# A change to a kernel

A Trainium2 kernel in raw Bass. Each change is traced through the code before it is run; then its result is given, and at the end why.

## The inputs

From the reference program:

~~~python
D_MODEL = 1024
BATCH = 1
SEQ = 256
DEPTH = 1
N_MEM = 256
ATTN_HEADS = 8
ATTN_HEAD_DIM = D_MODEL // 16
DILATED_PATTERNS = ((128, 1), (512, 4), (2048, 16))
RET_HEADS = 4
RET_QK_DIM = D_MODEL // 16
RET_V_DIM = D_MODEL // 8
RET_CHUNK = 128
RET_BASE_EXP = 5
ATTN_WIDTH = ATTN_HEADS * ATTN_HEAD_DIM
RET_QK_WIDTH = RET_HEADS * RET_QK_DIM
RET_V_WIDTH = RET_HEADS * RET_V_DIM
MIX_WIDTH = ATTN_WIDTH + RET_V_WIDTH
IN_PROJ_COLS = 3 * ATTN_WIDTH + 2 * RET_QK_WIDTH + 2 * RET_V_WIDTH
MEM_HEADS = 4
MEM_HEAD_DIM = D_MODEL // MEM_HEADS
N_GROUPS = 4
EXPERTS_PER_GROUP = 8
N_EXPERTS = N_GROUPS * EXPERTS_PER_GROUP
EXPERT_TOP_K = 2
EXPERT_FF = D_MODEL // 2
MOE_BLOCK = 128
NORM_EPS = 1e-6
GN_EPS = 1e-5
NEG_INF = -1e30
DEPTH_2 = 2
HEAD_DIM = 64
BLK = 128
GRID_W = 64
WIN_HEADS = 4
WIN_KV_HEADS = 2
WINDOW = 128
MLA_HEADS = 4
MLA_Q_RANK = 256
MLA_KV_RANK = 128
MLA_NOPE = 64
MLA_ROPE = 32
MLA_V = 64
AX_HEADS = 4
AX_KV_HEADS = 2
DIFF_HEADS = 4
DIFF_QK = 32
def setup_inputs(seed=0):
    out = dict(first_inputs(seed))
    for name, value in second_inputs(seed + 1).items():
        if name != "x":
            out[name + "_2"] = value
    return out
def setup_inputs(seed=0):
    import zlib
    import numpy as np
    out = dict(_drawn_inputs(seed))
    spreads = {}
    factors = {'attn_q_norm_w': 2.729,
     'mem_q_norm_w': 3.449,
     'mem_k_norm_w': 3.367,
     'win_sink_2': 8.0,
     'mla_q_norm_2': 8.0,
     'mla_kv_norm_2': 8.0,
     'ax_q_norm_2': 8.0,
     'ax_k_norm_2': 8.0,
     'diff_subln_2': 8.0}
    for name, (base, spread) in spreads.items():
        noise = np.random.default_rng([zlib.crc32(name.encode()), seed]).standard_normal(out[name].shape)
        drawn = base * np.exp(spread * noise) if base else spread * noise
        out[name] = jnp.asarray(drawn.astype(out[name].dtype))
    for name, factor in factors.items():
        out[name] = (out[name] * factor).astype(out[name].dtype)
    return out
~~~

## The kernel

This version passes the check below. Parts that the changes do not touch are left out, as marked.

~~~python
from contextlib import ExitStack
import numpy as np
import concourse.bass as bass
from concourse import mybir
F32 = mybir.dt.float32
F32R = mybir.dt.float32r
I32 = mybir.dt.int32
ALU = mybir.AluOpType
ACT = mybir.ActivationFunctionType
X = mybir.AxisListType.X
P = 128
S = 256
NT = S // P
D = 1024
KD = D // P
CH = 2048
# ... lines 17 to 20 left out
MH, MD = 4, 256
PROJ1 = 3 * AH * AD + 2 * RH * 64 + 2 * RH * RV
NE, EG, NG = 32, 8, 4
FE = 512
CAP = 32
TEAM = P // CAP
TEAMS = NE // TEAM
# ... lines 28 to 30 left out
DFF = 2816
FT = DFF // P
FTW = 3 * D
# ... lines 34 to 41 left out
N_CONST = 9
LROW = 384 + 4 + 128 + 2
DENSE1, DENSE2 = 32, 14
# ... lines 45 to 48 left out
def bc(ap, n):
    return ap.unsqueeze(len(ap.shape)).to_broadcast(list(ap.shape) + [n])
class Steps:
    def __init__(self, eng, sem):
        self.eng, self.sem, self.n, self.base = eng, sem, 0, 0
    def then(self, ins):
        ins.then_inc(self.sem, 1)
        self.n += 1
        return ins
    def sync(self):
        self.eng.wait_ge(self.sem, self.base + self.n)
    def link(self, ins):
        self.then(ins)
        self.sync()
# ... lines 63 to 65 left out
def build(nc, d_x, d_mem, d_w1, d_we, d_wf, d_w2, d_cT1, d_row1, d_wr, d_cT2, d_row2, d_ln, d_tab, d_bias, d_out):
    ctx = ExitStack()
    with ctx:
# ... lines 69 to 82 left out
        ident = sb("ident", [P, P])
        before = sb("before", [P, P])
# ... lines 85 to 103 left out
        xTh = at("xTh", xT_at, [P, KD, S], F32R)
# ... lines 105 to 107 left out
        proj = at("proj", work, [P, NT, PROJ1])
        xn = at("xn", work, [P, NT, D])
        mq = at("mq", work + 8192, [P, NT, D])
# ... lines 111 to 113 left out
        mv = at("mv", work + 45056, [P, NT, D])
        cat = at("cat", work + 53248, [P, NT, D])
        memt = at("memt", work + 53248, [P, NT, D])
        mk = at("mk", work + 53248, [P, NT, D])
        tmp = at("tmp", work + 61440, [P, D])
# ... lines 119 to 132 left out
        wh = [at(f"wh{i}", work + i * 4 * FTW, [P, FTW], F32R) for i in range(2)]
        wl = [at(f"wl{i}", work + (2 + i) * 4 * FTW, [P, FTW], F32R) for i in range(2)]
        xh = at("xh", work + 16 * FTW, [P, KD, S], F32R)
        xl = at("xl", work + 16 * FTW + 8192, [P, KD, S], F32R)
# ... lines 137 to 141 left out
        proj2 = at("proj2", work, [P, NT, PROJ2])
# ... lines 143 to 151 left out
        bank = [ctx.enter_context(nc.psum_tensor(f"bank{i}", [P, 512], F32)) for i in range(8)]
        def sem(name):
            return ctx.enter_context(nc.semaphore(name))
        first_in = sem("first_in")
        consts_in = sem("consts_in")
# ... lines 157 to 168 left out
        d_used = sem("d_used")
# ... lines 170 to 172 left out
        sumsq = sem("sumsq")
        var_ok = sem("var_ok")
        pow_ok = sem("pow_ok")
        pool_step = sem("pool_step")
        xn_ok = sem("xn_ok")
        t_src = sem("t_src")
        t_ps = sem("t_ps")
        t_out = sem("t_out")
        den_a = sem("den_a")
# ... lines 182 to 210 left out
        m_yA = sem("m_yA")
        m_yV = sem("m_yV")
# ... lines 213 to 218 stand in the diff
        wl_ok = sem("wl_ok")
        f_gu = sem("f_gu")
        f_sg = sem("f_sg")
        f_h = sem("f_h")
        f_dn = sem("f_dn")
# ... lines 224 to 235 left out
        ss, rs = small[:, 0:2], small[:, 4:6]
        ssq = small[:, 8:40].rearrange("p (t h) -> p t h", t=NT)
        rsq = small[:, 40:72].rearrange("p (t h) -> p t h", t=NT)
# ... lines 239 to 249 left out
        def tok(i):
            return slice(i * P, (i + 1) * P)
# ... lines 252 to 286 left out
        for h in range(4):
# ... lines 288 to 291 left out
            units2.append(Unit([q], [k], [proj2[:, t, c:c + 64] for t in range(NT)], 64 ** -0.5,
                               cat2[:, :, 512 + h * 64:512 + (h + 1) * 64]))
        for h in range(BH):
            q, _ = head_rows(qkT2, 10 + h, 0, BQ)
            _, k = head_rows(qkT2, 14 + h, 0, BQ)
            units2.append(Unit([q], [k], [vm[:, t, h, :] for t in range(NT)], BQ ** -0.5,
# ... lines 298 to 304 stand in the diff
            return range(v * FTW // CH, ((v + 1) * FTW - 1) // CH + 1)
        last_tile = {v % FSLOTS: v for v in range(FT)}
        D_AT = 9
        e_slot = [(DENSE1 + j) % SLOTS1 for j in range(SLOTS1)] + list(range(SLOTS1, SLOTS))
        dense_slot = [(D_AT + c) % SLOTS for c in range(DENSE2)]
        last_dense = {s: c for c, s in enumerate(dense_slot)}
        class Run:
            def __init__(self, slots, lands, parts, highs, used, high, low_v, low_p, t, th):
                self.slots, self.lands, self.parts, self.highs = slots, lands, parts, highs
                self.used, self.high, self.low_v, self.low_p, self.t, self.th = used, high, low_v, low_p, t, th
            def width(self, c):
# ... lines 316 to 318 left out
        def run1(r):
            first = [0, 8, 20, 24, 28]
# ... lines 321 to 325 left out
        runs1 = [run1(r) for r in range(5)]
        def run2(l, r):
            chunks = [range(0, PART2[3]), range(PART2[4], DENSE2)][r]
            land = [dense_ready(l, c) for c in chunks]
            done = l * (DENSE2 - 1) + DENSE1 + r * PART2[3]
            low_v = l * (DENSE2 - 5) + (DENSE1 - 10 + r * (PART2[3] - 2))
            return Run([s for s, _ in land], [v for _, v in land], [[(4, D), (8, D), (9, W3)], [(4, D)]][r], high2,
                       l * DENSE2 + (DENSE1 + chunks[0]), done, low_v, l * 4 + (10 + 2 * r),
                       l * T2 + (T1 + [4, 19][r]), l * 8 + (20 + 4 * r))
        def act_high(act, run, c):
# ... lines 336 to 341 stand in the diff
            eng.wait_ge(dh_ok, run.high + (c + 1))
            n, s = run.width(c), run.slots[c]
            eng.tensor_tensor(slot_r[s][:, 0:n], slot[s][:, 0:n], run.highs[c % 2][:, 0:n].bitcast(F32),
                              ALU.subtract).then_inc(dlp_ok if c < 2 else dlv_ok, 1)
        def act_high_T(act, run, weights=None):
            for j in range(4):
                act.wait_ge(t_ps, run.t + (j + 1))
                if weights is None:
                    ins = act.activation(xTh[:, 2 * j:2 * j + 2].rearrange("p k s -> p (k s)"), bank[4 + j][:], ACT.Copy)
                else:
                    for b in range(2):
                        k = 2 * j + b
                        ins = act.activation(xTh[:, k], bank[4 + j][:, b * S:(b + 1) * S], ACT.Copy,
                                             scale=weights[:, k:k + 1])
                ins.then_inc(th_ok, 1)
        def dve_low_T(dve, run, dst, weights=None):
# ... lines 358 to 375 left out
        def inverse_root(pool, dst):
            half = minus_half[:, 0:1]
            for _ in range(len(dst.shape) - 2):
                half = half.unsqueeze(1)
            pool.tensor_tensor(dst, dst, half.to_broadcast(list(dst.shape)), ALU.pow).then_inc(pow_ok, 1)
        LAST = {}
        for n_c, (e, c) in enumerate(TEAM_CHUNKS):
            LAST[e, "u" if c < 4 else "d"] = n_c + 1
        def load_turns(eng):
# ... lines 385 to 392 stand in the diff
                    ins = pe.matmul(bank[0][:, i * 64:i * 64 + NG + NE], xT[:, k, tok(i)], wr[:, k],
                                    start=(k == 0), stop=(k == KD - 1))
# ... lines 395 to 401 left out
            last = load_turns(pe)
# ... lines 403 to 467 left out
        def act_moe(act, st):
            act.wait_ge(r_ok, 1)
            act.activation(gs[:, 0:10], gs[:, 0:10], ACT.Exp).then_inc(r_ex, 1)
            last = load_turns(act)
# ... lines 472 to 495 left out
        def dve_moe(dve, st):
            dve_T(dve, xT, KD, 34, colw[:, 8])
            el, em, key = route[:, 0], route[:, 1], route[:, 2]
            first, second = route[:, 3], route[:, 4]
# ... lines 500 to 546 left out
            last = load_turns(dve)
# ... lines 548 to 586 left out
            ins.then_inc(x_ok, 1)
# ... lines 588 to 597 left out
        def layer_loads(sp):
            for p in range(2):
                sp.sem_inc(f_land[p], 16)
            with sp.Fori(0, LAYERS) as l:
                for f in range(2):
                    g = l * 2 + f
                    def tile(v, p):
                        sp.wait_ge(f_land[p], (g * (FT // 2) + v // 2 + 1) * 16)
                        sp.dma_start(ring[:, bass.ds(ring_tile(v), FTW)], d_wf[g * FT + v]).then_inc(f_land[p], 16)
                    for v in range(FSLOTS):
                        if f == 0:
                            sp.wait_ge(wl_ok, g * FFN_W + (2 * last_tile[v] + 2))
                        else:
                            sp.wait_ge(d_used, l * DENSE2 + (DENSE1 + 1 + max(last_dense[s] for s in chunks_in(v))))
                        tile(v, v % 2)
                    with sp.Fori(FSLOTS // 2, FT // 2) as i:
                        for p in range(2):
                            sp.wait_ge(wl_ok, g * FFN_W + i * 4 + (2 * p + FFN_W + 2 - 2 * FSLOTS))
                            sp.wait_ge(f_land[p], (g * (FT // 2) + i + 1) * 16)
                            sp.dma_start(ring[:, bass.ds(ring_tile(i * 2 + p), FTW)],
                                         d_wf[g * FT + i * 2 + p]).then_inc(f_land[p], 16)
                    if f == 0:
                        for c in range(DENSE2):
                            s = dense_slot[c]
                            if c < SLOTS:
                                sp.wait_ge(wl_ok, g * FFN_W + (FFN_W + 2 * max(last_tile[q] for q in tiles_in(s)) + 2))
# ... lines 624 to 640 stand in the diff
            if f == 0:
# ... lines 642 to 648 stand in the diff
            pe.wait_ge(t_out, tb + 4)
            def up(t, p):
                pe.wait_ge(wl_ok, g * FFN_W + t * 2 + (FFN_W + 1))
                for m in range(2):
                    for k in range(KD):
                        cols = slice(k * 2 * P + m * P, k * 2 * P + (m + 1) * P)
                        for n, (w, v) in enumerate(((wh, xh), (wh, xl), (wl, xh))):
# ... lines 656 to 662 stand in the diff
                    for v, w in ((hh, wh), (hl, wh), (hh, wl)):
                        for c in range(2):
# ... lines 665 to 670 stand in the diff
                for p in range(2):
                    up(i * 2 + (p + 1), 1 - p)
# ... lines 673 to 679 stand in the diff
            for j in range(4):
                act.wait_ge(t_ps, tb + (j + 1))
                act.activation(xh[:, 2 * j:2 * j + 2].rearrange("p k s -> p (k s)"), bank[4 + j][:], ACT.Copy)\
# ... lines 683 to 685 left out
            def high(t, p, down):
                cols = slice(2 * D, FTW) if down else slice(0, 2 * D)
                n = cols.stop - cols.start
                act.activation(wh[p][:, cols], ring[:, bass.ds(ring_tile(t) + cols.start, n)], ACT.Copy).then_inc(wh_ok, 1)
            def landed(t, half, p):
                act.wait_ge(f_land[p], (g * (FT // 2) + half + 2) * 16)
            def silu(t, p):
                act.wait_ge(f_gu, g * FT + t + 1)
                act.activation(sg[:, p], bank[4 + p][:, 0:S], ACT.Silu).then_inc(f_sg, 1)
            def down_free(t):
                act.wait_ge(f_dn, g * (FT + 1) + t + 1)
# ... lines 697 to 712 left out
        def dve_ffn(dve, st, l, f):
            g = l * 2 + f
            tb = l * T2 + (T1 + (0 if f == 0 else T2 - 4))
            for j in range(4):
                dve.wait_ge(t_ps, tb + (j + 1))
# ... lines 718 to 721 left out
            def low(t, half, p, down):
                cols = slice(2 * D, FTW) if down else slice(0, 2 * D)
                n = cols.stop - cols.start
                dve.wait_ge(wh_ok, g * FFN_W + t * 2 + (2 if down else 1))
                dve.tensor_tensor(wl[p][:, cols], ring[:, bass.ds(ring_tile(t) + cols.start, n)],
                                  wh[p][:, cols].bitcast(F32), ALU.subtract).then_inc(wl_ok, 1)
            def hidden(t, p):
                dve.wait_ge(f_sg, g * FT + t + 1)
                dve.tensor_tensor(hf[:, p], sg[:, p], bank[4 + p][:, S:2 * S], ALU.mult).then_inc(f_hv, 1)
                dve.wait_ge(f_hv, (g * FT + t) * 2 + 1)
                dve.tensor_copy(hh[p][:], hf[:, p]).then_inc(f_hv, 1)
                dve.wait_ge(f_hv, (g * FT + t) * 2 + 2)
# ... lines 734 to 737 left out
            st.then(dve.tensor_scalar(x[:], x[:], ALPHA, None, ALU.mult))
            with dve.Fori(0, FT // 2 - 1) as i:
                for p in range(2):
                    hidden(i * 2 + p, p)
                    low(i * 2 + (p + 1), 0, 1 - p, True)
                    low(i * 2 + (p + 2), 0, p, False)
# ... lines 744 to 761 stand in the diff
            st.then(dve.tensor_copy(nrd[:, 0, 0:1], bn[:, 0, 0, 0:1]))
            for i in range(NT):
                st.then(dve.bn_aggr(mean[:, i], bn[:, i].rearrange("p c k -> p (c k)")))
            st.sync()
            dve.tensor_scalar(rs, mean[:, :, 1], 1.0, EPS2, ALU.mult, ALU.add).then_inc(var_ok, 1)
            dve.wait_ge(ln_in, (l * 3 + n + 1) * 16)
            for i in range(NT):
                st.then(dve.scalar_tensor_tensor(x[:, i], x[:, i], mean[:, i, 0:1], ln[:, 0], ALU.subtract, ALU.mult))
            st.sync()
            dve.wait_ge(pow_ok, l * POW2 + (POW1 + [1, 4, 5][n]))
            for i in range(NT):
                ins = dve.scalar_tensor_tensor(x[:, i], x[:, i], rs[:, i:i + 1], ln[:, 1], ALU.mult, ALU.add)
                if i < NT - 1:
                    ins.then_inc(x0_ok, 1)
            ins.then_inc(x_ok, 1)
        CQ = B0
        def pe_layers(pe, tokens):
            with pe.Fori(0, LAYERS) as l:
# ... lines 780 to 786 stand in the diff
                        pe.wait_ge(den_a, l * 3 + 7)
                        pe.wait_ge(den_v, l * 3 + 7)
                    pe_part(pe, run2(l, 0), n, xTl2, n)
                pe.wait_ge(den_a, l * 3 + 8)
                pe.wait_ge(t_src, l * 2 + 5)
                pe_T(pe, [[proj2[:, i, CQ + b * P:CQ + (b + 1) * P] for i in range(NT)] for b in range(3)], tb + 4)
                pe.wait_ge(t_out, tb + 6)
                s, value = dense_ready(l, PART2[3])
                pe.wait_ge(d_land[s], value)
                pe.wait_ge(den_a, l * 3 + 9)
# ... lines 797 to 802 left out
                ins.then_inc(d_used, 1)
# ... lines 804 to 806 left out
                pe.wait_ge(t_out, tb + 11)
                def between(u):
                    if 1 <= u < 5:
# ... lines 810 to 812 left out
                        if j >= 2:
                            pe.wait_ge(t_out, tb + (10 + j))
# ... lines 815 to 818 left out
                        ins.then_inc(t_ps, 1)
                    if u == 13:
                        pe.wait_ge(t_out, tb + 15)
# ... lines 822 to 825 left out
                pe.wait_ge(t_src, l * 2 + 6)
                pe_T(pe, tokens(cat2), tb + 15)
                pe.wait_ge(t_out, tb + 19)
                pe_part(pe, run2(l, 1), 0, xTl2, 0)
                pe_ffn(pe, l, 1, tokens)
        def act_layers(act, st):
            with act.Fori(0, LAYERS) as l:
                act.wait_ge(x_ok, l * 3 + 3)
# ... lines 834 to 837 left out
                act.wait_ge(x_ok, l * 3 + 4)
                act.dma_start(bias[:].rearrange("p h t s -> p (h t s)"), d_bias[1]).then_inc(bias_in, 16)
                tb = l * T2 + (T1 + 4)
                used = l * DENSE2 + DENSE1
                run = run2(l, 0)
                act.wait_ge(f_dn, (l * 2 + 1) * (FT + 1))
                act_high(act, run, 0)
# ... lines 845 to 852 stand in the diff
                act.wait_ge(d_used, used + PART2[4])
                for i in range(NT):
                    ins = act.activation(qm[:, i].rearrange("p h d -> p (h d)"), bank[i][:, 0:BH * BQ], ACT.Copy)
                ins.then_inc(c_a, 1)
                run = run2(l, 1)
                def between(u):
                    if u == 6:
                        act.wait_ge(t_ps, tb + 15)
# ... lines 861 to 864 left out
                act.wait_ge(t_src, l * 2 + 6)
# ... lines 866 to 870 left out
        def dve_layers(dve, st):
            before_layers = st.n
            with dve.Fori(0, LAYERS) as l:
                st.base, st.n = l * DVE_PAD + before_layers, 0
                dve_ffn(dve, st, l, 0)
                tb = l * T2 + (T1 + 4)
                used = l * DENSE2 + DENSE1
# ... lines 878 to 884 left out
                dve.tensor_reduce(lam2, prod, X, ALU.add).then_inc(lam_in, 1)
                def squares():
                    dve.wait_ge(den_a, l * 3 + 7)
# ... lines 888 to 933 left out
                dve.wait_ge(d_used, used + PART2[4])
# ... lines 935 to 943 left out
                def between(u):
                    if 1 <= u < 5:
                        j = u - 1
                        dve.wait_ge(t_ps, tb + (12 + j))
                        dve.tensor_copy(qkT2[0:BQ, 10 + 2 * j:12 + 2 * j, :],
                                        bank[6 + j % 2][0:BQ].rearrange("p (b s) -> p b s", b=2)).then_inc(t_out, 1)
                    if u == 13:
# ... lines 951 to 954 left out
                        dve.tensor_scalar(rsq[:, :, 0:4], ssq[:, :, 0:4], 1.0 / 64, EPS2, ALU.mult, ALU.add).then_inc(var_ok, 1)
                    if u == 15:
                        dve.wait_ge(pow_ok, l * POW2 + (POW1 + 3))
                        st.link(dve.tensor_scalar(rsq[:, :, 0:4], rsq[:, :, 0:4], row2[:, 517:518], None, ALU.mult))
                        for i in range(NT):
                            od = cat2[:, i, 768:1024].rearrange("p (h d) -> p h d", h=4)
                            ins = dve.tensor_tensor(od, od, bc(rsq[:, i, 0:4], 64), ALU.mult)
                            if i < NT - 1:
                                st.link(ins)
                        ins.then_inc(t_src, 1)
                dve_units(dve, st, units2, lg2, l * UNITS2 + UNITS1, old=1, between=between)
                run = run2(l, 1)
# ... lines 967 to 974 stand in the diff
        def pool_layers(pool, st):
            before_layers = st.n
            def rotate(x1, x2, cos, sin, y1, y2, t):
                st.then(pool.tensor_tensor(t[0], x1, cos, ALU.mult))
                st.then(pool.tensor_tensor(t[1], x2, sin, ALU.mult))
                st.then(pool.tensor_tensor(t[2], x1, sin, ALU.mult))
# ... lines 981 to 989 left out
            with pool.Fori(0, LAYERS) as l:
                st.base, st.n = l * POOL_PAD + before_layers, 0
                pool.wait_ge(var_ok, l * VAR2 + (VAR1 + 1))
# ... lines 993 to 995 left out
                pool.wait_ge(var_ok, l * VAR2 + (VAR1 + 2))
# ... lines 997 to 1031 left out
        def _(sp):
# ... lines 1033 to 1039 left out
            for t in (before, ones, iota, rel, desc, rope):
                n = int(np.prod(t.shape[1:]))
                dst = t[:] if len(t.shape) == 2 else t[:].rearrange(
# ... lines 1043 to 1053 left out
            if STOP <= 2:
                sp.wait_ge(x_ok, STOP)
# ... lines 1056 to 1058 left out
            def expert_chunk(turn, j):
                e, c = TEAM_CHUNKS[j]
                src = d_we[((turn % TEAMS) * TEAM + e) * 6 + c]
                s = e_slot[j % SLOTS]
                sp.dma_start(slot[s], src).then_inc(e_land[s], 16)
            for j in range(SLOTS):
                sp.wait_ge(d_used, min(DENSE1 - SLOTS1 + j + 1, DENSE1))
                expert_chunk(0, j)
            last = load_turns(sp)
# ... lines 1068 to 1074 left out
            for j in range(SLOTS, 2 * SLOTS):
                sp.wait_ge(e_used, last * 24 + (j - SLOTS + 1))
                expert_chunk(last, j)
            if STOP <= 3:
                sp.wait_ge(x_ok, STOP)
# ... lines 1080 to 1082 left out
            sp.wait_ge(e_used, last * 24 + 24)
            layer_loads(sp)
            sp.wait_ge(x_ok, 3 + 3 * LAYERS)
            sp.dma_start(d_out.rearrange("(t p) d -> p t d", p=P), x[:]).then_inc(out_done, 16)
            sp.wait_ge(out_done, 16)
        def pe_T(pe, srcs, base, rows=P, credit=0):
            for j in range(0, len(srcs), 2):
                n = j // 2
                if n >= 4:
                    pe.wait_ge(t_out, base + (n - 3))
                for b, src in enumerate(srcs[j:j + 2]):
# ... lines 1094 to 1102 stand in the diff
                if c < 2:
                    pe.wait_ge(dlp_ok, run.low_p + (c + 1))
                else:
                    pe.wait_ge(dlv_ok, run.low_v + (c - 1))
# ... lines 1107 to 1124 stand in the diff
                ins = act.activation(dst[:, c0:c1], bank[sel + c0 // 512][:, 0:c1 - c0], ACT.Copy)
            ins.then_inc(den_a, 1)
        def evac_dve(dve, n, base_used, dst, width=D):
            dve.wait_ge(d_used, base_used)
            sel = 4 * (n % 2) + 2
            for c0 in range(0, width, 512):
                c1 = min(c0 + 512, width)
                ins = dve.tensor_copy(dst[:, c0:c1], bank[sel + c0 // 512][:, 0:c1 - c0])
            ins.then_inc(den_v, 1)
        def dve_T(dve, dst, nblocks, base, weights=None, rows=P):
            for j in range(0, nblocks, 2):
                b = min(2, nblocks - j)
                dve.wait_ge(t_ps, base + (j // 2 + 1))
                src = bank[4 + (j // 2) % 4][0:rows, 0:b * S].rearrange("p (b s) -> p b s", b=b)
# ... lines 1139 to 1186 left out
        def act_units(act, units, lg, n0, old=0, between=None):
            for u, unit in enumerate(units):
# ... lines 1189 to 1194 left out
                for i in range(NT):
                    if unit.bias is None:
                        src, dst, scale = bank[b][:, i * S:(i + 1) * S], lg[:, b, i, 0:S], unit.scale
                    else:
                        w = S + (unit.sink is not None)
                        src = dst = lg[:, b, i, 0:w]
                        scale = 1.0
                    ins = act.activation(dst, src, ACT.Exp, bias=nmax[:, b, i:i + 1], scale=scale,
                                         accum_out=den[:, b, i:i + 1])
# ... lines 1204 to 1210 left out
        def dve_logits(dve, st, u, n, unit, lg, old):
# ... lines 1212 to 1216 left out
            src = bank[b][:].rearrange("p (i s) -> p i s", i=NT)
# ... lines 1218 to 1227 left out
        def dve_output(dve, st, u, n, unit):
# ... lines 1229 to 1231 left out
            src = bank[4 + b][:, 0:NT * unit.dv].rearrange("p (i d) -> p i d", i=NT)
# ... lines 1233 to 1244 left out
        def dve_units(dve, st, units, lg, n0, old=0, between=None):
# ... lines 1246 to 1274 left out
        POW_NORM = [1, 2, 9, 11]
# ... lines 1276 to 1280 left out
        def _(pool):
            st = Steps(pool, pool_step)
            st.link(pool.memset(minus_half[:], -0.5))
            def rows(k):
                pool.wait_ge(sumsq, k + 1)
                power(pool, st, rs, ss, 1.0 / D, EPS1)
            def heads(k, n, width):
                pool.wait_ge(var_ok, k)
# ... lines 1289 to 1295 left out
            heads(1, MH, MD)
# ... lines 1297 to 1299 left out
            for h in range(RH):
                pool.wait_ge(var_ok, 3 + h)
# ... lines 1302 to 1307 stand in the diff
                return
            rows(3)
# ... lines 1310 to 1313 left out
        def _(pe):
            pe.wait_ge(first_in, 32)
            pe.wait_ge(z_ok, 1)
            def tokens(t):
                return [[t[:, i, b * P:(b + 1) * P] for i in range(NT)] for b in range(KD)]
            pe.wait_ge(xn_ok, 1)
# ... lines 1320 to 1323 left out
            pe.wait_ge(den_a, 2)
            pe.wait_ge(den_v, 2)
            pe.wait_ge(xn_ok, 2)
            pe_T(pe, tokens(xn), 4)
            pe.wait_ge(t_src, 1)
            pe.wait_ge(t_out, 8)
            pe_T(pe, tokens(mk), 8)
            for n in (2, 3, 4):
                if n == 3:
                    pe.wait_ge(t_out, 12)
                if n == 4:
                    pe.wait_ge(den_a, 3)
                    pe.wait_ge(den_v, 3)
                pe_part(pe, runs1[1], n - 2, xTl1, n)
            pe.wait_ge(den_a, 5)
            pe.wait_ge(t_src, 2)
# ... lines 1340 to 1343 left out
            def between(u):
                if u < 2 * RH:
                    if u % 2 == 1:
                        pe_ret_values(pe, u // 2)
                    elif u > 0:
                        pe_ret_scores(pe, u // 2)
            pe.wait_ge(consts_in, 16 * N_CONST)
            pe_units(pe, units1[:AH], lg1, 0, between=between)
            pe.wait_ge(t_src, 3)
            pe_T(pe, tokens(cat), 18)
            pe.wait_ge(t_out, 22)
# ... lines 1355 to 1367 stand in the diff
            pe.wait_ge(o_ok, UNITS1)
            pe_T(pe, tokens(cat), 30)
# ... lines 1370 to 1373 left out
            pe_moe(pe, tokens)
# ... lines 1375 to 1378 left out
        def _(act):
            st = Steps(act, act_step)
            def norm(k, src, dst):
                for i in range(NT):
                    ins = act.activation(tmp[:], src[:, i], ACT.Square, accum_out=ss[:, i:i + 1])
                    if i < NT - 1:
                        st.link(ins)
                ins.then_inc(sumsq, 1)
                act.wait_ge(pow_ok, POW_NORM[k])
# ... lines 1388 to 1393 stand in the diff
            for c in range(2):
                act_high(act, runs1[0], c)
            act_high_T(act, runs1[0], colw[:, 0])
            for c in range(2, 4):
                act_high(act, runs1[0], c)
# ... lines 1399 to 1410 stand in the diff
            act.wait_ge(lgam, 3)
            act.activation(lt[:, 3], lt[:, 2], ACT.Ln).then_inc(lgam, 1)
            act.wait_ge(den_v, 5)
            act.wait_ge(den_a, 5)
            act.activation(proj[:, :, 2560:3072], proj[:, :, 2560:3072], ACT.Silu).then_inc(gate_ok, 1)
# ... lines 1416 to 1423 left out
                act_high(act, runs1[2], c)
            act_units(act, units1[:AH], lg1, 0, between=between)
# ... lines 1426 to 1442 stand in the diff
            act_high_T(act, runs1[4])
            for c in range(2, 4):
# ... lines 1445 to 1452 stand in the diff
            act_layers(act, st)
        @block.vector
        def _(dve):
            st = Steps(dve, dve_step)
            dve.sem_inc(wl_ok, 2 * FT)
            dve.memset(zeros[:], 0.0).then_inc(z_ok, 1)
            def head_squares(src, heads, width):
                for i in range(NT):
                    t = tmp[:, 0:heads * width].rearrange("p (h w) -> p h w", h=heads)
                    st.link(dve.tensor_tensor(t, src[i], src[i], ALU.mult))
                    ins = dve.tensor_reduce(ssq[:, i, 0:heads], t, X, ALU.add)
                    if i < NT - 1:
                        st.link(ins)
                ins.then_inc(var_ok, 1)
            def head_scale(k, src, heads, width, post):
                dve.wait_ge(pow_ok, k)
                for i in range(NT):
                    ins = dve.tensor_tensor(src[i], src[i], bc(rsq[:, i, 0:heads], width), ALU.mult)
# ... lines 1471 to 1486 stand in the diff
                low(dve, runs1[0], c)
            evac_dve(dve, 0, PART1[1], mk[:, 1])
            low(dve, runs1[0], 5)
            dve.wait_ge(den_a, 1)
            dve.wait_ge(den_v, 1)
            mk_heads = [mk[:, i].rearrange("p (h w) -> p h w", h=MH) for i in range(NT)]
            head_squares(mk_heads, MH, MD)
# ... lines 1494 to 1499 left out
            dve.wait_ge(consts_in, 16 * N_CONST)
# ... lines 1501 to 1505 left out
            def project(c):
                low(dve, runs1[1], c)
                if c == 5:
                    dve.wait_ge(den_a, 3)
# ... lines 1510 to 1518 left out
            dve.tensor_scalar(lt[:, 2], lt[:, 1], 1.0, None, ALU.add).then_inc(lgam, 1)
# ... lines 1520 to 1523 left out
            def exponents(h):
# ... lines 1525 to 1527 left out
                dve.scalar_tensor_tensor(dec[:, h % 2], rel[:, 1], lgm[:, RH + h:RH + h + 1], dec[:, h % 2],
                                         ALU.mult, ALU.add).then_inc(rd_in, 1)
# ... lines 1530 to 1534 left out
            def ret_out(h):
# ... lines 1536 to 1543 left out
                ins.then_inc(var_ok, 1)
                dve.wait_ge(pow_ok, 5 + h)
# ... lines 1546 to 1562 left out
            dve.wait_ge(ro_ok, RH)
            dve.wait_ge(o_ok, AH)
            dve.tensor_tensor(cat[:, :, 512:1024], cat[:, :, 512:1024], proj[:, :, 2560:3072], ALU.mult).then_inc(t_src, 1)
# ... lines 1566 to 1589 stand in the diff
            if STOP <= 3:
                return
            dve_layers(dve, st)
def lay_out(a):
    f32 = np.float32
    a = {k: np.asarray(v) for k, v in a.items()}
    def chunks(w, widths):
        out, c = [], 0
        for n in widths:
            per = CH // n if n == D else KD
# ... lines 1600 to 1610 left out
    down = a["w_exp_down"][0].reshape(NE, 2, 2, P, D).transpose(0, 1, 3, 2, 4).reshape(NE, 2, P, CH)
# ... lines 1612 to 1687 left out
~~~

## The check

Each version is built for the chip and then run in the instruction-level simulator with its race detector on. The run must end, and the outputs must be finite and agree with the reference within bounds. A version can fail by a data race, a semaphore race, a deadlock, NaN or inf, wrong values, a read of memory that it has not written, or a refusal by the build. The simulator fills memory that was never written with NaN and refuses most reads of bytes that still belong to an earlier tile.

## Change 1, to the kernel above

~~~diff
--- before.py
+++ after.py
@@ -213,6 +213,11 @@
         m_sc = sem("m_sc")
         x_ok = sem("x_ok")
         x0_ok = sem("x0_ok")
+        half_ok = sem("half_ok")
+        fhalf_ok = sem("fhalf_ok")
+        xn1_ok = sem("xn1_ok")
+        sq_a = sem("sq_a")
+        mq_a = sem("mq_a")
         xh_ok = sem("xh_ok")
         xl_ok = sem("xl_ok")
         wh_ok = sem("wh_ok")
@@ -298,7 +303,7 @@
                                cat2[:, :, 256 + h * 64:256 + (h + 1) * 64]))
         PART1 = [0, 4, 8, 12, 16, 20, 24, 28, 32]
         PART2 = [0, 4, 8, 9, 10, 14]
-        COPY1 = [1, 2, 3, 4, 5, 5, 6, 6]
+        X01 = 2
         def tiles_in(s):
             return range(s * CH // FTW, ((s + 1) * CH - 1) // FTW + 1)
         def chunks_in(v):
@@ -336,6 +341,8 @@
             act.wait_ge(d_land[run.slots[c]], run.lands[c])
             if c >= 2:
                 act.wait_ge(d_used, run.used + (c - 1))
+            elif run is not runs1[0]:
+                act.wait_ge(d_used, run.used)
             n = run.width(c)
             act.activation(run.highs[c % 2][:, 0:n], slot[run.slots[c]][:, 0:n], ACT.Copy).then_inc(dh_ok, 1)
         def low(eng, run, c):
@@ -385,8 +392,7 @@
             eng.wait_ge(n_ok, 1)
             return eng.value_load(last_turn[0:1, 0:1], min_val=TEAMS - 1, max_val=TEAMS * (S // CAP) - 1)
         def pe_moe(pe, tokens):
-            pe.wait_ge(xn_ok, 4)
-            pe_T(pe, tokens(xn), 34)
+            pe_tiles_T(pe, xn, 34, (xn_ok, 4), (xn1_ok, 2))
             pe.wait_ge(t_out, 38)
             for i in range(NT):
                 for k in range(KD):
@@ -624,17 +630,6 @@
                             else:
                                 sp.wait_ge(d_used, l * DENSE2 + (DENSE1 + c - SLOTS + 1))
                             sp.dma_start(slot[s], d_w2[l * DENSE2 + c]).then_inc(d_land[s], 16)
-        def pe_x_T(pe, first, both, base):
-            for i in range(NT):
-                if i == 0:
-                    pe.wait_ge(x0_ok, first)
-                else:
-                    pe.wait_ge(x_ok, both)
-                for b in range(KD):
-                    ins = pe.transpose(bank[4 + b // 2][:, (b % 2) * S + i * P:(b % 2) * S + (i + 1) * P],
-                                       x[:, i, b * P:(b + 1) * P], ident[:])
-                    if i == NT - 1 and b % 2 == 1:
-                        ins.then_inc(t_ps, 1)
         def pe_ffn(pe, l, f, tokens):
             g = l * 2 + f
             tb = l * T2 + (T1 + (0 if f == 0 else T2 - 4))
@@ -642,7 +637,7 @@
                 pe.wait_ge(x_ok, l * 3 + 3)
                 pe_T(pe, tokens(x), tb)
             else:
-                pe_x_T(pe, l * 3 + 2, l * 3 + 5, tb)
+                pe_tiles_T(pe, x, tb, (x0_ok, l * 3 + (X01 + 2)), (x_ok, l * 3 + 5))
             for b in range(4):
                 ins = pe.matmul(bank[b][:], zeros[:, 0:P], zeros[:], start=True, stop=False, skip_group_check=True)
             ins.then_inc(f_dn, 1)
@@ -656,7 +651,7 @@
                             ins = pe.matmul(bank[4 + p][:, m * S:(m + 1) * S], w[p][:, cols], v[:, k],
                                             start=(k == 0 and n == 0), stop=(k == KD - 1 and n == 2))
                 ins.then_inc(f_gu, 1)
-            def down(t, p):
+            def down(t, p, last=False):
                 pe.wait_ge(f_h, g * FT + t + 1)
                 pe.wait_ge(wl_ok, g * FFN_W + t * 2 + (FFN_W + 2))
                 for i in range(NT):
@@ -665,6 +660,8 @@
                             ins = pe.matmul(bank[2 * i + c][:], v[p][:, tok(i)],
                                             w[p][:, 2 * D + c * 512:2 * D + (c + 1) * 512],
                                             start=False, stop=False, skip_group_check=True)
+                    if last and i == 0:
+                        ins.then_inc(fhalf_ok, 1)
                 ins.then_inc(f_dn, 1)
             up(0, 0)
             with pe.Fori(0, FT // 2 - 1) as i:
@@ -673,7 +670,7 @@
                     down(i * 2 + p, p)
             up(FT - 1, 1)
             down(FT - 2, 0)
-            down(FT - 1, 1)
+            down(FT - 1, 1, last=True)
         def act_ffn(act, l, f):
             g = l * 2 + f
             tb = l * T2 + (T1 + (0 if f == 0 else T2 - 4))
@@ -744,18 +741,17 @@
             hidden(FT - 2, 0)
             low(FT - 1, 0, 1, True)
             hidden(FT - 1, 1)
-            dve.wait_ge(f_dn, (g + 1) * (FT + 1))
-            layer_norm(dve, st, l, 2 * f, 0.5)
+            layer_norm(dve, st, l, 2 * f, 0.5, (fhalf_ok, g + 1), (f_dn, (g + 1) * (FT + 1)))
         def load_ln(act, l, n):
             act.dma_start(ln[:].rearrange("p a d -> p (a d)"), d_ln[l * 3 + n]).then_inc(ln_in, 16)
-        def layer_norm(dve, st, l, n, scale):
+        def layer_norm(dve, st, l, n, scale, *waits):
             st.sync()
             for i in range(NT):
+                dve.wait_ge(*waits[i])
                 for c in range(2):
                     part = x[:, i, c * 512:(c + 1) * 512]
                     st.then(dve.scalar_tensor_tensor(part, bank[2 * i + c][:], scale, part, ALU.mult, ALU.add))
-            st.sync()
-            for i in range(NT):
+                st.sync()
                 for c in range(2):
                     st.then(dve.bn_stats(bn[:, i, c], x[:, i, c * 512:(c + 1) * 512]))
             st.sync()
@@ -780,7 +776,7 @@
                 pe_ffn(pe, l, 0, tokens)
                 tb = l * T2 + (T1 + 4)
                 used = l * DENSE2 + DENSE1
-                pe_x_T(pe, l * 3 + 1, l * 3 + 4, tb)
+                pe_tiles_T(pe, x, tb, (x0_ok, l * 3 + (X01 + 1)), (x_ok, l * 3 + 4))
                 pe.wait_ge(t_out, tb + 4)
                 for n in range(3):
                     if n == 2:
@@ -845,8 +841,7 @@
                 act_high(act, run, 1)
                 act_high_T(act, run)
                 stream(lambda c: act_high(act, run, c), run, 2,
-                       [lambda n=n, width=width: evac_act(act, n, used + PART2[n + 1], 0,
-                                                          proj2[:, 0, n * D:n * D + width], width)
+                       [lambda n=n, width=width: evac_act(act, n, l * 4 + (9 + n), proj2[:, 0, n * D:n * D + width], width)
                         for n, width in enumerate((D, D, W3))])
                 act.wait_ge(lam_in, l + 1)
                 act.activation(lam2, lam2, ACT.Exp).then_inc(lam_ex, 1)
@@ -967,8 +962,7 @@
                 dve_low_T(dve, run, xTl2, colw2[:, 0:KD])
                 low(dve, run, 2)
                 low(dve, run, 3)
-                dve.wait_ge(d_used, used + DENSE2)
-                layer_norm(dve, st, l, 1, 1.0)
+                layer_norm(dve, st, l, 1, 1.0, (half_ok, l * 4 + 12), (d_used, used + DENSE2))
                 dve_ffn(dve, st, l, 1)
                 st.sync()
                 st.pad(DVE_PAD)
@@ -1094,9 +1088,16 @@
                     for i in range(NT):
                         ins = pe.transpose(bank[4 + n % 4][0:rows, b * S + i * P:b * S + (i + 1) * P], src[i], ident[:])
                 ins.then_inc(t_ps, 1)
+        def pe_tiles_T(pe, src, base, wait0, wait1):
+            for i, (ready, value) in enumerate((wait0, wait1)):
+                pe.wait_ge(ready, value)
+                for b in range(KD):
+                    ins = pe.transpose(bank[4 + b // 2][:, (b % 2) * S + i * P:(b % 2) * S + (i + 1) * P],
+                                       src[:, i, b * P:(b + 1) * P], ident[:])
+                    if i == NT - 1 and b % 2 == 1:
+                        ins.then_inc(t_ps, 1)
         def pe_part(pe, run, part, xl, n):
             sel = 4 * (n % 2)
-            k = 0
             end, width = run.parts[part]
             first = run.parts[part - 1][0] if part else 0
             for c in range(first, end):
@@ -1107,18 +1108,22 @@
                 per = KD // (end - first)
                 wh, wl = (w[:, 0:per * width].rearrange("p (k n) -> p k n", k=per)
                           for w in (run.highs[c % 2], slot_r[run.slots[c]]))
-                for kk in range(per):
-                    for i in range(NT):
-                        for m, (v, w) in enumerate(((xTh, wh), (xTh, wl), (xl, wh))):
-                            for c0 in range(0, width, 512):
-                                c1 = min(c0 + 512, width)
-                                ins = pe.matmul(bank[sel + 2 * i + c0 // 512][:, 0:c1 - c0], v[:, k, tok(i)],
-                                                w[:, kk, c0:c1], start=(k == 0 and m == 0),
-                                                stop=(k == KD - 1 and m == 2))
-                    k += 1
+                steps = [(kk, i) for kk in range(per) for i in range(NT)]
+                if c == end - 1:
+                    steps.sort(key=lambda s: s[1])
+                for kk, i in steps:
+                    k = (c - first) * per + kk
+                    for m, (v, w) in enumerate(((xTh, wh), (xTh, wl), (xl, wh))):
+                        for c0 in range(0, width, 512):
+                            c1 = min(c0 + 512, width)
+                            ins = pe.matmul(bank[sel + 2 * i + c0 // 512][:, 0:c1 - c0], v[:, k, tok(i)],
+                                            w[:, kk, c0:c1], start=(k == 0 and m == 0),
+                                            stop=(k == KD - 1 and m == 2))
+                    if c == end - 1 and (kk, i) == (per - 1, 0):
+                        ins.then_inc(half_ok, 1)
                 ins.then_inc(d_used, 1)
-        def evac_act(act, n, base_used, copied, dst, width=D):
-            act.wait_ge(d_used, base_used)
+        def evac_act(act, n, parts, dst, width=D):
+            act.wait_ge(half_ok, parts)
             sel = 4 * (n % 2)
             for c0 in range(0, width, 512):
                 c1 = min(c0 + 512, width)
@@ -1302,6 +1307,7 @@
                 power(pool, st, rs, mean[:, :, 1], 1.0, GN_EPS)
             rows(2)
             lows(runs1[3])
+            pool.wait_ge(sq_a, 1)
             heads(7, MH, MD)
             lows(runs1[4])
             if STOP <= 2:
@@ -1355,13 +1361,13 @@
             pe_part(pe, runs1[2], 0, xTl1, 0)
             if STOP == 1:
                 return
-            pe.wait_ge(xn_ok, 3)
-            pe_T(pe, tokens(xn), 22)
+            pe_tiles_T(pe, xn, 22, (xn_ok, 3), (xn1_ok, 1))
             pe.wait_ge(t_out, 26)
             if STOP == 1:
                 return
             pe_part(pe, runs1[3], 0, xTl1, 0)
             pe.wait_ge(t_src, 4)
+            pe.wait_ge(mq_a, 1)
             pe_T(pe, tokens(mq), 26)
             pe.wait_ge(t_out, 30)
             pe_units(pe, units1[AH:], lg1, AH, old=1)
@@ -1388,6 +1394,15 @@
                 for i in range(NT):
                     ins = act.activation(dst[:, i], src[:, i], ACT.Copy, scale=rs[:, i:i + 1])
                 ins.then_inc(xn_ok, 1)
+            def norm_tile(k):
+                for i in range(NT):
+                    act.wait_ge((x0_ok, x_ok)[i], k - 1)
+                    ins = act.activation(tmp[:], x[:, i], ACT.Square, accum_out=ss[:, i:i + 1])
+                    if i < NT - 1:
+                        st.link(ins)
+                ins.then_inc(sumsq, 1)
+                act.wait_ge(pow_ok, POW_NORM[k])
+                act.activation(xn[:, 0], x[:, 0], ACT.Copy, scale=rs[:, 0:1]).then_inc(xn_ok, 1)
             act.wait_ge(mem_in, 16)
             norm(0, memt, memt)
             act.wait_ge(first_in, 32)
@@ -1399,12 +1414,12 @@
             act.wait_ge(consts_in, 16 * N_CONST)
             norm(1, x, xn)
             stream(lambda c: act_high(act, runs1[0], c), runs1[0], 4,
-                   [lambda: evac_act(act, 0, PART1[1], 0, mk[:, 0]), lambda: evac_act(act, 1, PART1[2], 0, mv[:, 0])])
+                   [lambda: evac_act(act, 0, 1, mk[:, 0]), lambda: evac_act(act, 1, 2, mv[:, 0])])
             act_high(act, runs1[1], 0)
             act_high_T(act, runs1[1], colw[:, 1])
             act_high(act, runs1[1], 1)
             stream(lambda c: act_high(act, runs1[1], c), runs1[1], 2,
-                   [lambda n=n: evac_act(act, n, PART1[n + 1], 0, proj[:, 0, (n - 2) * D:(n - 1) * D])
+                   [lambda n=n: evac_act(act, n, n + 1, proj[:, 0, (n - 2) * D:(n - 1) * D])
                     for n in (2, 3, 4)])
             act.wait_ge(lgam, 1)
             act.activation(lt[:, 1], lt[:, 0], ACT.Exp).then_inc(lgam, 1)
@@ -1426,17 +1441,25 @@
             act_high_T(act, runs1[2], colw[:, 5])
             for c in range(2, 4):
                 act_high(act, runs1[2], c)
-            act.wait_ge(d_used, PART1[6])
+            norm_tile(2)
             act_high(act, runs1[3], 0)
-            act.wait_ge(x_ok, 1)
-            norm(2, x, xn)
             act_high(act, runs1[3], 1)
             act_high_T(act, runs1[3], colw[:, 6])
             for c in range(2, 4):
                 act_high(act, runs1[3], c)
             if STOP == 1:
                 return
-            evac_act(act, 0, PART1[7], 0, mq[:, 0])
+            evac_act(act, 0, 7, mq[:, 0])
+            for h in range(MH):
+                ins = act.activation(tmp[:, h * MD:(h + 1) * MD], bank[h // 2][:, h % 2 * MD:(h % 2 + 1) * MD],
+                                     ACT.Square, accum_out=ssq[:, 0, h:h + 1])
+            ins.then_inc(sq_a, 1)
+            act.wait_ge(pow_ok, 10)
+            act.wait_ge(den_a, 6)
+            for h in range(MH):
+                head = mq[:, 0, h * MD:(h + 1) * MD]
+                ins = act.activation(head, head, ACT.Copy, scale=rsq[:, 0, h:h + 1])
+            ins.then_inc(mq_a, 1)
             for c in range(2):
                 act_high(act, runs1[4], c)
             act_units(act, units1[AH:], lg1, AH, old=1)
@@ -1445,8 +1468,7 @@
                 act_high(act, runs1[4], c)
             if STOP <= 2:
                 return
-            act.wait_ge(x_ok, 2)
-            norm(3, x, xn)
+            norm_tile(3)
             act_moe(act, st)
             if STOP <= 3:
                 return
@@ -1471,16 +1493,22 @@
                     if i < NT - 1:
                         st.link(ins)
                 ins.then_inc(post, 1)
-            def residual(n, base_used, post_value):
-                dve.wait_ge(d_used, base_used)
-                for i in range(NT):
+            def residual(parts, k):
+                dve.wait_ge(consts_in, 16 * N_CONST)
+                for i in range(NT):
+                    if i == 0:
+                        dve.wait_ge(half_ok, parts)
+                    else:
+                        dve.wait_ge(d_used, PART1[parts])
                     for j in range(2):
-                        ins = dve.tensor_tensor(x[:, i, j * 512:(j + 1) * 512], bank[4 * (n % 2) + 2 * i + j][:],
+                        ins = dve.tensor_tensor(x[:, i, j * 512:(j + 1) * 512], bank[2 * i + j][:],
                                                 x[:, i, j * 512:(j + 1) * 512], ALU.add)
-                        if i + j < 2:
-                            st.then(ins)
-                st.sync()
-                ins.then_inc(x_ok, 1)
+                        if j == 0:
+                            st.link(ins)
+                    ins.then_inc((x0_ok, x_ok)[i], 1)
+                dve.wait_ge(x_ok, k - 1)
+                dve.wait_ge(pow_ok, POW_NORM[k])
+                dve.tensor_scalar(xn[:, 1], x[:, 1], rs[:, 1:2], None, ALU.mult).then_inc(xn1_ok, 1)
             dve.wait_ge(first_in, 32)
             dve_low_T(dve, runs1[0], xTl1, colw[:, 0])
             for c in range(2, 5):
@@ -1566,24 +1594,26 @@
             dve_low_T(dve, runs1[2], xTl1, colw[:, 5])
             for c in range(2, 4):
                 low(dve, runs1[2], c)
-            residual(0, PART1[6], 1)
+            residual(6, 2)
             if STOP == 1:
                 return
             dve_low_T(dve, runs1[3], xTl1, colw[:, 6])
             for c in range(2, 4):
                 low(dve, runs1[3], c)
             evac_dve(dve, 0, PART1[7], mq[:, 1])
-            dve.wait_ge(den_a, 6)
             dve.wait_ge(den_v, 6)
-            mq_heads = [mq[:, i].rearrange("p (h w) -> p h w", h=MH) for i in range(NT)]
-            head_squares(mq_heads, MH, MD)
-            head_scale(10, mq_heads, MH, MD, t_src)
+            head = mq[:, 1].rearrange("p (h w) -> p h w", h=MH)
+            squares = proj[:, 1, 0:D].rearrange("p (h w) -> p h w", h=MH)
+            st.link(dve.tensor_tensor(squares, head, head, ALU.mult))
+            dve.tensor_reduce(ssq[:, 1, 0:MH], squares, X, ALU.add).then_inc(var_ok, 1)
+            dve.wait_ge(pow_ok, 10)
+            dve.tensor_tensor(head, head, bc(rsq[:, 1, 0:MH], MD), ALU.mult).then_inc(t_src, 1)
             dve_T(dve, mqT, KD, 26, colw[:, 7])
             dve_units(dve, st, units1[AH:], lg1, AH, old=1)
             dve_low_T(dve, runs1[4], xTl1)
             for c in range(2, 4):
                 low(dve, runs1[4], c)
-            residual(0, PART1[8], 2)
+            residual(8, 3)
             if STOP <= 2:
                 return
             dve_moe(dve, st)
~~~

### Trace

1. Hunks in order, without judgement.
- New semaphores: `half_ok`, `fhalf_ok`, `xn1_ok`, `sq_a`, `mq_a`. `X01 = 2` replaces `COPY1`.
- `act_high`: chunks 0 and 1 of every run but `runs1[0]` wait `d_used >= run.used`.
- `pe_x_T` becomes `pe_tiles_T(pe, src, base, wait0, wait1)`, now also used on `xn` at bases 22 and 34.
- `down(..., last=True)` increments `fhalf_ok` after tile 0.
- `layer_norm` takes a wait per token tile and does the stats per tile.
- `pe_part` sorts the last chunk by token tile and increments `half_ok`; `evac_act` waits `half_ok`.
- Pool waits `sq_a` before `heads(7, ...)`; PE waits `mq_a` before transposing `mq`.
- `norm_tile` on ACT; `residual` on DVE increments `x0_ok`, `x_ok` and `xn1_ok`, and writes `xn[:, 1]`.
- The norm of `mq` is split: ACT takes tile 0 through `tmp`, DVE takes tile 1 through `squares = proj[:, 1, 0:D]`.

2. `half_ok` numbering. Each `pe_part` call increments once, at `c == end - 1 and (kk, i) == (per - 1, 0)`. `runs1[0]` has two parts (1, 2), `runs1[1]` three (3 to 5), then one each for `runs1[2]`, `[3]`, `[4]` (6, 7, 8). Users: mk 1, mv 2, `n + 1` for n = 2..4 gives 3..5, residual 6, mq 7, residual 8. In a layer, `l * 4 + (9 + n)` gives 9, 10, 11 and the second run 12; with l = 1, 13 to 16. All agree.

3. Does the sort break accumulation? `k = (c - first) * per + kk`. With one chunk of per = 4 as the last of two, `steps` becomes (0,0),(1,0),(2,0),(3,0),(0,1)...; k runs 4..7 for i = 0. The start at k = 0, m = 0 is still the first write to each bank, since tile i owns banks `sel + 2 * i` and the next one. By the time (per-1, 0) finishes, banks sel and sel+1 are complete. The remaining matmuls write sel+2 and sel+3, so an ACT read of sel meets no bank conflict. The TensorE page of the Trainium skill says MATMULs complete in program order, which supports the increment.

4. Does `evac_act` waiting on `half_ok` lose protection of `highs`? The old wait covered the last chunk's use of the `highs` buffers. `elif run is not runs1[0]: act.wait_ge(d_used, run.used)` takes its place. For `run2(l, 0)`, `l * DENSE2 + (DENSE1 + chunks[0])` is 32 at l = 0, all of the first layer's chunks. For `run2(l, 1)` it is 42, which ACT has already met. The constructor lines of `run1` are left out; `first = [0, 8, 20, 24, 28]` gives the run starts. For 8, PE reaches that count from chunks whose highs were issued earlier on ACT, so no cycle shows.

5. `x0_ok` counts. Residuals give 1 and 2; `layer_norm` gives one each, three a layer. After norm 0 of layer l: 2 + 3l + 1, matching `X01 + 1`; after norm 1, `X01 + 2`. `x_ok` stays 1, 2, MoE 3, then layers. Agreed.

6. `residual` against `norm_tile`, k = 2. DVE: half_ok 6, x tile 0 from banks 0 and 1, x0_ok 1; d_used 24, x tile 1, x_ok 1; then `pow_ok` 9. ACT squares tile 0 after x0_ok 1, tile 1 after x_ok 1, raises sumsq; Pool's `rows(2)` waits sumsq 3 and raises pow_ok to 9. Neither DVE nor ACT waits for the other's xn half. PE waits xn_ok 3 and xn1_ok 1. With k = 3: x0_ok 2, x_ok 2, pow_ok 11, xn1_ok 2. No cycle. `rs[:, 1:2]` is a [P, 1] scalar, legal on VectorE.

7. `fhalf_ok`. In `down`, i is the outer loop, so after i = 0 banks 0 and 1 are finished while PE writes 2 and 3. The value `g + 1` is one per FFN: l = 0, f = 1 waits 2. DVE reads bank 2*i + c, so tile 0 reads 0 and 1. Sound. `layer_norm`'s `st.sync()` within the loop orders the x update before `bn_stats`.

8. mq tile 0 on ACT. `bank[h // 2]` columns `h % 2 * 256` onward are heads 0..3 in banks 0 and 1; DVE meanwhile evacuates banks 2 and 3. `tmp` was last written by `norm_tile(2)`, whose sumsq led to the pow_ok wait that ACT passed. Accumulators go to `ssq[:, 0, h]`; Pool waits var_ok 7 and sq_a 1 before using both rows. Then pow_ok 10 and den_a 6 (two, three, and mq) precede the scaling in place, and mq_a orders PE. Sound.

9. mq tile 1 on DVE. `squares = proj[:, 1, 0:D]` is a new scratch; which bytes is it? `proj = at("proj", work, [P, NT, PROJ1])`; PROJ1 = 3*8*64 + 2*4*64 + 2*4*128 = 1536 + 512 + 1024 = 3072, which the slice `proj[:, :, 2560:3072]` and three D-wide evacuations confirm. A row of tile 0 is 3072 * 4 = 12288 bytes, so `proj[:, 1, 0:1024]` covers work + 12288 to work + 16384.
`mq = at("mq", work + 8192, [P, NT, D])`: tile 1 begins at 8192 + 1024 * 4 = 12288 and ends at 16384. Offsets are bytes, as `xn` (8192 bytes) at `work` followed by `mq` at +8192, and `wh` at `i * 4 * FTW`, show.
So `squares` and `head = mq[:, 1]` are the same bytes, element for element.

10. Run it. `evac_dve(dve, 0, PART1[7], mq[:, 1])` puts q there; `den_v` 6 is met. `st.link(dve.tensor_tensor(squares, head, head, ALU.mult))` reads q and writes q*q over q. Does anything restore q? The next line reduces `squares` into `ssq[:, 1]`, which is the right sum of squares, so Pool produces the right rsq. Then `dve.tensor_tensor(head, head, bc(rsq[:, 1, 0:MH], MD), ALU.mult)` reads `head`, now q squared, and stores q²·rsq. No line between rewrites `mq[:, 1]` from the banks. The removed `head_squares` used `tmp` at work + 61440, which did not overlap.

11. Would the checker stop earlier on this? The writes are by one engine, linked by `st.link` and the var_ok/pow_ok chain, so no unordered access; the bytes are written and finite. Positive q²·rsq replaces signed q for tokens 128 to 255. It is transposed to `mqT`, scaled by the mem q weight (enlarged by 3.449 in the inputs), and gives the logits of the memory attention; signs and magnitudes are lost. Softmax stays finite. The residual carries the error into x for half of the tokens, and into routing, FFN and output.

12. Remaining: `pe_tiles_T` writes banks 4 to 7 with t_ps raised on odd b of the last tile, four increments, matching `pe_T`. Lines of `stream`, `at` and `dve_T` are partly left out; nothing printed contradicts the above.

13. Weighing: the synchronisation closes in each printed place. The aliasing in steps 9 and 10 happens on every schedule, with finite wrong numbers. The forecast is wrong values; the remaining doubt is whether the bound is loose enough to absorb a damaged memory-attention query in half of the tokens, which the input scaling makes unlikely.

Verdict before the run: it gives wrong values (chance of passing: 4 in 100).

### Result

The version read memory that it had not written, or went out of bounds.

~~~text
RuntimeError: Attempt to read data for sbuf tensor mq_77 (id: 34) accessed memory that's potentially conflicting with
  - proj_75 (line 71, 
~~~

## Trying a fix

Step 9 already names this overlap: `squares` is written as `proj_75` over `mq[:, 1]`, then `head` is read as `mq_77`. The message, cut after line 71, refuses that read. Free scratch is required; `xn[:, 1]` is dead there, whereas ACT concurrently uses `tmp`.

~~~diff
--- before.py
+++ after.py
@@ -1604,5 +1604,5 @@
             dve.wait_ge(den_v, 6)
             head = mq[:, 1].rearrange("p (h w) -> p h w", h=MH)
-            squares = proj[:, 1, 0:D].rearrange("p (h w) -> p h w", h=MH)
+            squares = xn[:, 1].rearrange("p (h w) -> p h w", h=MH)
             st.link(dve.tensor_tensor(squares, head, head, ALU.mult))
             dve.tensor_reduce(ssq[:, 1, 0:MH], squares, X, ALU.add).then_inc(var_ok, 1)
~~~

`xn[:, 1]` covers work + 4096 to work + 8192, so q in `mq[:, 1]` survives. DVE has passed `d_used` 28, hence PE has finished transposing `xn`; `residual(8, 3)` rewrites it only later. No count or allocation changes. The remaining risk is a tensor declared in a left-out line that lives on those bytes, or a second fault that the first one hid. Both look unlikely. Chance of passing: 87 in 100.

The patched version passed the check.

The run confirms that scratch in `xn[:, 1]` removes the refusal and that the first fault hid no second one that this check finds; the patched version was not run on a chip. The patch cures the fault: q survives until it is scaled. It adds no wait and gives up nothing of the split norm. `xn[:, 0]`, transposed by the same `d_used` count, looks like another place. That no tensor declared in a left-out line lives on the bytes of `xn[:, 1]` was a guess, flagged in the forecast; for `xn[:, 0]` it is still a guess.

## Why change 1 failed

The deciding rule is the one that the check states: most reads of bytes that still belong to an earlier tile are refused. A name matters, not only an address: writing through one tensor takes the bytes from the other. That the refused read is the scaling by `rsq[:, 1, 0:MH]` is likely, not stated. Before the change `head_squares` put its squares in `tmp`, clear of `mq`.

A chip would be harmed too, by the code alone: q squared times rsq would replace q for tokens 128 to 255, in finite numbers (not run).

The trace in hindsight. Step 11 went wrong: "the bytes are written and finite", so no earlier stop. It tested for a race and for unwritten memory, but left out the third refusal that the check itself prints: a read of "bytes that still belong to an earlier tile". Steps 9 and 10 had already shown two names on one range, a write through `squares` and a later read through `head`. Asking which name wrote last would have given the refusal before any value could be compared. Step 13 repeats the error.

Steps 9 and 10 stand: the byte sums and the lost q are right, and the patched version, which moves nothing but `squares`, passes.

Step 4 misdescribes one count: `run2(l, 0)` at l = 0 waits for 32, the `DENSE1` chunks used before the layers, not chunks of the first layer. No fault follows from it. Step 3's example also does not occur in the printed lists: `PART1` and `PART2` advance by four chunks or by one, so `per` is 2 (k is 6 and 7 in the last chunk) or 8, never 4 as the last of two; its conclusion about the start flag holds all the same.

To carry over. When a change moves scratch into another named tensor placed by hand, compare byte ranges with the live operand; if they overlap, most later reads through the old name are refused by the ownership check before wrong values are compared, unless the bytes have first been written again through the old name.
